# A change to a kernel

A Trainium2 kernel in Tile for eight cores. Each change is traced through the code before it is run; then its result is given, and at the end why.

## The inputs

From the reference program:

~~~python
D_MODEL = 1024
BATCH = 1
SEQ = 256
DEPTH = 2
CHUNK = 64
MIX_WIDTH = D_MODEL
RWKV_HEADS = 8
RWKV_HEAD_DIM = 64
RWKV_WIDTH = RWKV_HEADS * RWKV_HEAD_DIM
DECAY_LORA = 64
ICL_LORA = 64
GATE_LORA = 128
RWKV_IN = 3 * RWKV_WIDTH + DECAY_LORA + ICL_LORA + GATE_LORA
RET_HEADS = 4
RET_QK_DIM = 64
RET_V_DIM = 128
RET_QK_WIDTH = RET_HEADS * RET_QK_DIM
RET_V_WIDTH = RET_HEADS * RET_V_DIM
RET_IN = 2 * RET_QK_WIDTH + 2 * RET_V_WIDTH
PROJ_WIDTH = RWKV_IN + RET_IN
D_FF = 2816
ROPE_BASE = 10000.0
NORM_EPS = 1e-6
LN_X_EPS = 64e-5
kernel_name = "hybrid_rwkv7_retnet_macaron_trunk"
_drawn_inputs = setup_float32
def setup_float32(seed: int = 0) -> dict:
    key = jax.random.key(0)
    ks = jax.random.split(key, 32)
    f32 = jnp.float32
    def nrm(k, shape, scale):
        return jax.random.normal(k, shape, f32) * scale
    decay_speed = -7.0 + 5.0 * jnp.linspace(0.0, 1.0, RWKV_WIDTH, dtype=f32) ** 0.85 + 0.5
    return {
        "x": nrm(ks[0], (BATCH, SEQ, D_MODEL), 1.0),
        "ffn1_norm": 1.0 + nrm(ks[1], (DEPTH, D_MODEL), 0.1),
        "ffn1_w_gate": nrm(ks[2], (DEPTH, D_MODEL, D_FF), D_MODEL ** -0.5),
        "ffn1_w_up": nrm(ks[3], (DEPTH, D_MODEL, D_FF), D_MODEL ** -0.5),
        "ffn1_w_down": nrm(ks[4], (DEPTH, D_FF, D_MODEL), D_FF ** -0.5),
        "mix_norm": 1.0 + nrm(ks[5], (DEPTH, D_MODEL), 0.1),
        "w_in": nrm(ks[6], (DEPTH, D_MODEL, PROJ_WIDTH), D_MODEL ** -0.5),
        "shift_mu": jax.random.uniform(ks[7], (DEPTH, RWKV_IN), f32),
        "w0": decay_speed[None, :] + nrm(ks[8], (DEPTH, RWKV_WIDTH), 0.1),
        "w_lora_up": nrm(ks[9], (DEPTH, DECAY_LORA, RWKV_WIDTH), 0.1),
        "a0": nrm(ks[10], (DEPTH, RWKV_WIDTH), 0.1),
        "a_lora_up": nrm(ks[11], (DEPTH, ICL_LORA, RWKV_WIDTH), 0.5 * ICL_LORA ** -0.5),
        "g_lora_up": nrm(ks[12], (DEPTH, GATE_LORA, RWKV_WIDTH), GATE_LORA ** -0.5),
        "k_k": 0.85 + nrm(ks[13], (DEPTH, RWKV_WIDTH), 0.05),
        "k_a": 1.0 + nrm(ks[14], (DEPTH, RWKV_WIDTH), 0.05),
        "r_k": nrm(ks[15], (DEPTH, RWKV_HEADS, RWKV_HEAD_DIM), 0.1),
        "ln_x_w": 1.0 + nrm(ks[16], (DEPTH, RWKV_WIDTH), 0.1),
        "ln_x_b": nrm(ks[17], (DEPTH, RWKV_WIDTH), 0.01),
        "w_out": nrm(ks[18], (DEPTH, MIX_WIDTH, D_MODEL), MIX_WIDTH ** -0.5),
        "ffn2_norm": 1.0 + nrm(ks[19], (DEPTH, D_MODEL), 0.1),
        "ffn2_w_gate": nrm(ks[20], (DEPTH, D_MODEL, D_FF), D_MODEL ** -0.5),
        "ffn2_w_up": nrm(ks[21], (DEPTH, D_MODEL, D_FF), D_MODEL ** -0.5),
        "ffn2_w_down": nrm(ks[22], (DEPTH, D_FF, D_MODEL), D_FF ** -0.5),
        "final_norm": 1.0 + nrm(ks[23], (D_MODEL,), 0.1),
    }
def setup_float32(seed=0):
    import zlib
    import numpy as np
    out = dict(_drawn_inputs(seed))
    spreads = {}
    factors = {'k_k': 3.041, 'ln_x_b': 8.0}
    for name, (base, spread) in spreads.items():
        noise = np.random.default_rng([zlib.crc32(name.encode()), seed]).standard_normal(out[name].shape)
        drawn = base * np.exp(spread * noise) if base else spread * noise
        out[name] = __import__('jax').numpy.asarray(drawn.astype(out[name].dtype))
    for name, factor in factors.items():
        out[name] = (out[name] * factor).astype(out[name].dtype)
    return out
def setup_inputs():
    return {k: jnp.asarray(v).astype(jnp.bfloat16) for k, v in setup_float32(0).items()}
~~~

## The kernel

This version passes the check below. Parts that the changes do not touch are left out, as marked.

~~~python
import math
import numpy as np
import ml_dtypes
import concourse.bass as bass
from concourse import mybir
BF = mybir.dt.bfloat16
F32 = mybir.dt.float32
A = mybir.AluOpType
AF = mybir.ActivationFunctionType
G = [list(range(8))]
AX = ("core_a", "core_b", "hbm")
CDEC = 0.5 * math.exp(-0.5)
def input_shard_spec():
    v = (None, AX)
    return {
        "ffn1_w_gate": (None, None, AX), "ffn1_w_up": (None, None, AX), "ffn1_w_down": (None, None, AX),
        "ffn2_w_gate": (None, None, AX), "ffn2_w_up": (None, None, AX), "ffn2_w_down": (None, None, AX),
        "w_out": (None, None, AX), "mix_norm": v, "ffn2_norm": v, "final_norm": (AX,),
        "w0": v, "a0": v, "k_k": v, "k_a": v, "ln_x_w": v, "ln_x_b": v, "r_k": (None, AX, None),
        "w_lora_up": (None, None, AX), "a_lora_up": (None, None, AX), "g_lora_up": (None, None, AX),
    }
def _consts():
# ... lines 23 to 78 left out
def kernel(tc, ins, outs):
    nc = tc.nc
    with (
        tc.sbuf_pool(name="sb", bufs=1) as sb,
        tc.sbuf_pool(name="tmp", bufs=1) as tp,
        tc.psum_pool(name="ps", bufs=1) as pp,
        nc.allow_low_precision(reason="bf16 operands, fp32 accumulation"),
        tc.manual_schedule(engines={mybir.EngineType.Activation, mybir.EngineType.PE, mybir.EngineType.DVE,
                                    mybir.EngineType.Pool}),
    ):
        Kern(tc, ins, outs, sb, tp, pp).run()
class Kern:
    def __init__(self, tc, ins, outs, sb, tp, pp):
        self.tc, self.nc, self.ins, self.outs = tc, tc.nc, ins, outs
        self.sb, self.tp, self.pp = sb, tp, pp
    def ps(self, name):
        return self.pp.tile([128, 512], F32, name=name, tag="ps", bufs=4)
    def pl(self, name):
        return self.pp.tile([128, 512], F32, name=name, tag="lw", bufs=4)
    def mm(self, out, lhsT, rhs, start=True, stop=True):
        return self.nc.tensor.matmul(out, lhsT=lhsT, rhs=rhs, start=start, stop=stop, skip_group_check=True)
    def act(self, out, in_, f, **kw):
        return self.nc.scalar.activation(out, in_, f, **kw)
    def tt(self, out, a, b, op=A.mult):
        return self.nc.vector.tensor_tensor(out, a, b, op=op)
    def ts(self, out, a, s1, s2=None, op0=A.mult, op1=None):
        if op1 is None:
            return self.nc.vector.tensor_scalar(out, a, s1, None, op0=op0)
        return self.nc.vector.tensor_scalar(out, a, s1, s2, op0=op0, op1=op1)
    def stt(self, out, a, s, b, op0, op1):
        return self.nc.vector.scalar_tensor_tensor(out, a, s, b, op0=op0, op1=op1)
    def run(self):
        nc, sb, ins = self.nc, self.sb, self.ins
        sy, ac, gp = nc.sync, nc.scalar, nc.gpsimd
# ... lines 113 to 116 left out
        xin = sb.tile([128, 2, 1024], BF, name="xin", tag="io")
        for h in range(2):
            sy.dma_start(out=xin[:, h, :], in_=ins["x"][0][h * 128:(h + 1) * 128, :])
        self.cst = sb.tile([128, big.shape[1]], BF, name="cst")
        ac.dma_start(out=self.cst[:, 0:128], in_=cdram[:, 0:128])
        g1r = sb.tile([8, 128], BF, name="g1r")
# ... lines 123 to 128 left out
        xo = sb.tile([128, 2, 128], BF, name="xo")
# ... lines 130 to 135 left out
        pr_ = sb.tile([24, 64], BF, name="prows")
# ... lines 137 to 139 left out
        gr = sb.tile([7, 128], BF, name="gr")
# ... lines 141 to 150 left out
        lwr = sb.tile([128, 2, 2, 128], BF, name="lwr")
# ... lines 152 to 156 left out
        self.glu = sb.tile([128, 2, 64], BF, name="glu")
        sm.append((self.glu[:], ins["g_lora_up"][:, :, :].rearrange("l k c -> k l c")))
        self.dec = sb.tile([128, 384], BF, name="dec")
# ... lines 160 to 170 left out
        self.fing = sb.tile([128, 128], BF, name="fing")
        self.chunk(self.dec[0:1, 0:1], self.dec[:], ddram[bass.ds(pid // 2, 1), :, :].rearrange("o p c -> (o p) c"))
        self.lq = self.lq[:6] + self.lq[-1:] + self.lq[6:-1]
        self.epsn = sb.tile([128, 1], F32, name="epsn")
        gp.memset(self.epsn[:], 1e-6)
        self.epsx = sb.tile([128, 1], F32, name="epsx")
        gp.memset(self.epsx[:], 64e-5)
        self.lnh = sb.tile([128, 1], F32, name="lnh")
        gp.memset(self.lnh[:], math.log(0.5))
        self.ones = sb.tile([128, 128], F32, name="ones")
        gp.memset(self.ones[:], 1.0)
        self.oneb = sb.tile([8, 128], BF, name="oneb")
        gp.memset(self.oneb[:], 1.0)
        self.xg = [sb.tile([128, 8, 258], BF, name=f"xg{i}") for i in range(3)]
        for t in self.xg:
            gp.memset(t[:, :, 0:2], 0.0)
        self.xg = self.xg + self.xg
        self.ssq = {i: sb.tile([8, 514], BF, name=f"ssq{i}") for i in (1, 4)}
        self.sst = {i: [sb.tile([128, 8, 1], F32, name=f"sst{i}{h}") for h in range(2)] for i in (2, 3, 5)}
        self.mhalf = sb.tile([128, 1], F32, name="mhalf")
        gp.memset(self.mhalf[:], -0.5)
        self.deferred = []
        self.s1 = [sb.tile([1, 514], BF, name=f"s1{i}") for i in range(2)]
        for t in self.s1:
            gp.memset(t[:], 0.0)
        self.hb = [[sb.tile([128, 3, 128], BF, name=f"hb{j}{h}") for h in range(2)] for j in range(2)]
# ... lines 197 to 199 left out
        self.hall = [[(sb.tile([128, 8, 256], BF, name=f"hall{i}_{h}a"), sb.tile([128, 8, 128], BF, name=f"hall{i}_{h}b"))
                      for h in range(2)] for i in range(2)]
        self.hall = self.hall + self.hall
        self.mxr = [sb.tile([128, 8, 128], BF, name=f"mxr{i}") for i in range(2)]
        self.mxw = [sb.tile([128, 8, 128], BF, name=f"mxw{i}") for i in range(2)]
        self.fin = [sb.tile([128, 8, 65], F32, name=f"fin{h}") for h in range(2)]
# ... lines 206 to 213 left out
        self.xhi = sb.tile([128, 256], BF, name="xhi")
        self.xlo = sb.tile([128, 256], BF, name="xlo")
        gp.memset(self.xlo[:], 0.0)
        self.RB = sb.tile([128, 257], F32, name="RB")
        self.RQ = sb.tile([128, 256], F32, name="RQ")
        self.RT = sb.tile([128, 129], F32, name="RT")
# ... lines 220 to 244 left out
    def prep(self, gr):
        nc, sb = self.nc, self.sb
        eye = self.c("eye")
        p = self.ps("pprm")
        self.mm(p[:, 0:7], gr[:], eye[0:7, 0:7])
        self.gs = sb.tile([128, 7], F32, name="gs")
        self.ts(self.gs[:], p[:, 0:7], 1.0)
        self.mugd = self.gs[:, 5:7]
        for i in (0, 1, 4):
            self.ts(self.gs[:, i:i + 1], self.gs[:, i:i + 1], 0.5)
    def prep2(self, pr_, lwr):
        nc, sb = self.nc, self.sb
# ... lines 257 to 260 left out
        self.vec = v = sb.tile([128, 12, 2], F32, name="vec")
        self.ts(v[:], p2[:, 0:24].rearrange("p (i l) -> p i l", l=2), 1.0)
        self.vd = sb.tile([128, 6, 2], F32, name="vd")
# ... lines 264 to 268 left out
        self.lw = sb.tile([128, 2, 3, 128], BF, name="lw")
        self.brk = sb.tile([128, 2, 128], BF, name="brk")
        self.cen = sb.tile([128, 2, 2, 128], BF, name="cen2")
# ... lines 272 to 279 left out
    def c(self, k):
        a, b = self.off[k]
        return self.cst[:, a:b]
    def chunk(self, gate, out, in_):
        def go(gated):
            if gated and gate is not None:
                self.nc.gpsimd.memset(gate, 0.0)
            self.nc.sync.dma_start(out=out, in_=in_)
        self.lq.append(go)
    def ld(self, n, gated=True):
        for _ in range(min(n, len(self.lq))):
            self.lq.pop(0)(gated)
    def load_gu(self, l, w, step=4):
        t = self.sb.tile([128, 8 * 704 + 64], BF, name=f"wgu{l}{w}", tag="wgu", bufs=2)
        v = t[:, 0:5632].rearrange("p (k c) -> p k c", k=8)
        self.nc.gpsimd.memset(t[:, 5632:], 0.0)
        for k in range(0, 8, step):
            for i, n in enumerate(("gate", "up")):
                src = self.ins[f"ffn{w}_w_{n}"][l].rearrange("(k p) c -> p k c", p=128)
                o = k * 704 + i * 352
                self.chunk(t[0:1, o:o + 1], v[:, k:k + step, i * 352:(i + 1) * 352], src[:, k:k + step, :])
        return t
    def load_wd(self, l, w):
        t = self.sb.tile([128, 8, 3, 128], BF, name=f"wd{l}{w}", tag="wd", bufs=2)
        src = self.ins[f"ffn{w}_w_down"][l].rearrange("(r j) c -> r j c", r=8)
        for r in (0, 4):
            self.chunk(t[0:1, r, 0, 0:1], t[0:117, r:r + 4].rearrange("p r b c -> p r (b c)"),
                       src[r:r + 4, 0:351, :].rearrange("r (p b) c -> p r (b c)", b=3))
        self.chunk(None, t[117:118, :, 0, :], src[:, 351:352, :].rearrange("r o c -> o r c"))
        return t
    def load_win(self, l):
        pid = self.pid
        t = self.sb.tile([128, 8, 768], BF, name=f"win{l}", tag="win", bufs=2)
        src = self.ins["w_in"][l].rearrange("(k p) c -> p k c", p=128)
        hd = pid // 2
        def dm(o, n, s):
            self.chunk(t[0:1, 0, o:o + 1], t[:, :, o:o + n], src[:, :, s])
# ... lines 317 to 325 left out
    def load_wo(self, l):
        w = self.sb.tile([128, 8, 128], BF, name=f"wow{l}", tag="wow", bufs=2)
        r = self.sb.tile([128, 8, 128], BF, name=f"wor{l}", tag="wor", bufs=2)
        src = self.ins["w_out"][l]
        for h in range(2):
            pr = slice(h * 64, h * 64 + 64)
            self.chunk(w[h * 64:h * 64 + 1, 0, 0:1], w[pr], src[0:512, :].rearrange("(r q) d -> q r d", q=64))
            self.chunk(r[h * 64:h * 64 + 1, 0, 0:1], r[pr], src[512:1024, :].rearrange("(r q) d -> q r d", q=64))
        return w, r
    def bcast(self, dst, src, pat):
        cc = self.cc
        sem = cc.sems[self.nsem]
        self.nsem += 1
        inc = cc.remote_dma_broadcast_einops(dst, src, remote_sem=sem, repeat=pat)
        cc.wait_inc(sem, inc, acquire=[dst])
    def startup(self, xin, xo, g1r):
        nc, sb = self.nc, self.sb
        ident = self.c("eye")
        g1f = sb.tile([128, 8], F32, name="g1f")
        wm = sb.tile([128, 256], BF, name="warm")
# ... lines 346 to 353 left out
        junk = sb.tile([128, 1024], BF, name="junk")
        ssqt = sb.tile([128, 2], F32, name="ssqt")
        xg = self.xg[0]
        for h in range(2):
            for j in range(2):
                p = self.pp.tile([128, 512], BF, name="pst", tag="ps", bufs=4)
# ... lines 360 to 373 left out
        for h in range(2):
            m = sb.tile([128, 1], F32, name=f"mean0{h}")
# ... lines 376 to 378 left out
    def own_x(self):
        p = self.pp.tile([128, 256], BF, name="pst", tag="ps", bufs=4)
        for h in range(2):
            self.nc.tensor.transpose(p[:, h * 128:(h + 1) * 128], self.xo[:, h, :], self.c("eye"))
        self.ts(self.xhi[:], p[:], 1.0)
    def norm_R(self, h, m):
        r = self.tp.tile([128, 1], F32, name=f"rst{h}")
        self.nc.gpsimd.tensor_tensor(r[:], m, self.mhalf[:], op=A.pow)
        d = self.tp.tile([128, 128], F32, name=f"dgr{h}")
        self.ts(d[:], self.c("eye"), r[:])
        p = self.ps("psR")
        self.mm(p[:, 0:128], self.ones[:, :], d[:])
        self.act(self.RB[:, 1 + h * 128:129 + h * 128], p[:, 0:128], AF.Copy)
    def sum_m(self, xi, h):
        m = self.tp.tile([128, 1], F32, name=f"msum{h}")
        self.nc.vector.reduce_sum(m[:], self.sst[xi][h][:], axis=mybir.AxisListType.XY)
        return m[:]
    def send_x(self, hs, ps, s, gi, xo):
# ... lines 397 to 399 left out
        for h, p in zip(hs, ps):
            xs = tp.tile([128, 128], BF, name=f"xs{h}")
            self.ts(xs[:], p, self.gs[:, gi:gi + 1])
            self.bcast(self.xg[xo][:, :, 2 + h * 128:130 + h * 128], xs[:], "R p c -> S p R c")
        for h, p in zip(hs, ps):
            sq = tp.tile([128, 128], BF, name=f"sq{h}")
            self.act(sq[:], p, AF.Square, scale=s)
            sqs.append(sq)
        def rest():
            for h, p, sq in zip(hs, ps, sqs):
                q = self.ps("psq")
                if to_ffn:
                    self.mm(q[:, 0:1], sq[:], self.c("onec"))
                    sm = tp.tile([128, 1], F32, name=f"smt{h}")
# ... lines 414 to 428 left out
    def run_deferred(self):
        d, self.deferred = self.deferred, []
        for fn in d:
            fn()
    def ffn(self, fi, wgu, wd, xi, xo, gi, first=False, last=False, prep=None, loads=0):
        nc, tp = self.nc, self.tp
        xg = self.xg[xi]
        MB = (118, 117, 117)
        w = lambda k, b, t: wgu[:, k * 704 + t * 352 + b:k * 704 + t * 352 + b + 382:3]
        def gu(p, b, h, t, k):
            self.mm(p[:, 0:128], w(k, b, t), xg[:, k, 2 + h * 128:130 + h * 128], start=(k == 0), stop=(k == 7))
        R = lambda M, h: self.RB[:M, 1 + h * 128:129 + h * 128]
        def ev1(p, b, h):
            M = MB[b]
            t1 = tp.tile([128, 128], BF, name="t1", bufs=3)
            self.tt(t1[:M], p[:M, 0:128], R(M, h))
            sl = tp.tile([128, 128], BF, name="sil", bufs=3)
            self.act(sl[:M], t1[:M], AF.Silu)
            return sl
        def ev2(p, sl, b, h):
            M = MB[b]
            rs = tp.tile([128, 128], F32, name="rs", bufs=2)
            self.tt(rs[:M], sl[:M], R(M, h))
            hb = self.hb[fi % 2][h]
            self.tt(hb[:M, b, :], p[:M, 0:128], rs[:M])
            if b == 1:
                self.bcast(self.hall[fi][h][0][:118], hb[:118, 0:2, :].rearrange("p b c -> p (b c)"), "R p c -> S p R c")
            elif b == 2:
                self.bcast(self.hall[fi][h][1][:117], hb[:117, 2, :], "R p c -> S p R c")
        PG, PU = [None] * 3, [None] * 3
# ... lines 459 to 485 left out
        GB, UB, SB = [None] * 3, [None] * 3, [None] * 3
        def gB(b):
            GB[b] = self.ps(f"pg{b}")
            for k in range(8):
                gu(GB[b], b, 1, 0, k)
        def uB(b):
            UB[b] = self.pl(f"pu{b}")
            for k in range(8):
                gu(UB[b], b, 1, 1, k)
# ... lines 495 to 515 left out
        for h in range(2):
            pd = self.ps(f"pd{h}")
            sl = slice(h * 128, h * 128 + 128)
            if first and h == 1:
                self.warm(20, pd)
            if not first:
                self.mm(pd[:, 0:128], self.c("eye2"), self.xhi[:, sl], start=True, stop=False)
                self.mm(pd[:, 0:128], self.c("eye2"), self.xlo[:, sl], start=False, stop=False)
            for b in range(3):
                M = MB[b]
# ... lines 526 to 533 left out
            if h == 0:
                pend = rest
            else:
                self.deferred.append(rest)
    def hsl(self, fi, h, b, M, r):
        a, c = self.hall[fi][h]
        return c[:M, r, :] if b == 2 else a[:M, r, b * 128:b * 128 + 128]
    def final(self, fi, wd):
        nc, tp, sb = self.nc, self.tp, self.sb
        for h in range(2):
            pd = self.pl(f"pd{h}")
            payf = sb.tile([128, 65], F32, name=f"pay{h}")
            pay = payf[:].bitcast(BF)
            sl = slice(h * 128, h * 128 + 128)
            self.mm(pd[:, 0:128], self.xhi[:, sl], self.c("eye2"), start=True, stop=False)
            self.mm(pd[:, 0:128], self.xlo[:, sl], self.c("eye2"), start=False, stop=False)
            for b in range(3):
                M = 118 if b == 0 else 117
                for r in range(8):
                    self.mm(pd[:, 0:128], self.hsl(fi, h, b, M, r), wd[:M, r, b, :], start=False,
                            stop=(b == 2 and r == 7))
            self.tt(pay[:, 0:128], pd[:, 0:128], self.fing[:])
            jk = tp.tile([128, 128], BF, name="jk")
            self.act(jk[:], pd[:, 0:128], AF.Square, scale=0.5, accum_out=payf[:, 64:65])
            self.bcast(self.fin[h][:], payf[:], "R p c -> S p R c")
        o = sb.tile([128, 2, 8, 128], BF, name="o", tag="io")
        for h in range(2):
            fv = self.fin[h][:].bitcast(BF)
            st = sb.tile([128, 1], F32, name=f"st{h}")
            nc.vector.reduce_sum(st[:], self.fin[h][:, :, 64:65], axis=mybir.AxisListType.XY)
            l2 = sb.tile([128, 1], F32, name=f"l2{h}")
            self.act(l2[:], st[:], AF.Ln, scale=1.0 / 1024, bias=self.epsn[:])
            rr = sb.tile([128, 1], F32, name=f"rr{h}")
            self.act(rr[:], l2[:], AF.Exp, scale=-0.5, bias=self.lnh[:])
            self.ts(o[:, h, 0:5, :], fv[:, 0:5, 0:128], rr[:])
            self.act(o[:, h, 5:8, :], fv[:, 5:8, 0:128], AF.Copy, scale=rr[:])
            nc.sync.dma_start(out=self.outs[0][0][h * 128:(h + 1) * 128, :],
                              in_=o[:, h].rearrange("p r c -> p (r c)"))
    def fill(self, n):
        while self.fq and n > 0:
            c, fn = self.fq.pop(0)
            fn()
            n -= c
    def warm(self, n, p=None):
        p = p if p is not None else self.wb
        for _ in range(n):
            self.mm(p[:, 384:512], self.wm[:, 0:128], self.wm[:, 0:128], start=False, stop=True)
    def mixer(self, l, win, wo, xi, xo, gi):
        nc, tp = self.nc, self.tp
        gp = nc.gpsimd
        xg = self.xg[xi]
        V = lambda i: self.vec[:, i, l:l + 1]
        VD = lambda i: self.vd[:, i, l:l + 1]
        wow, wor = wo
        f = lambda n, sh, dt=BF: tp.tile(sh, dt, name=n)
        HP = [slice(0, 64), slice(64, 128)]
        v2 = lambda t: t[:].rearrange("p (c t) -> p c t", c=2)
        eye64, lev, mg = self.c("eye64"), self.c("lev"), self.c("maskg")
        def proj(p, col, ks):
            for k in ks:
                for h in range(2):
                    self.mm(p[HP[h], 0:129], win[:, k, col:col + 64], xg[:, k, 1 + 128 * h:130 + 128 * h],
                            start=(k == 0), stop=(k == 7))
        def mulR(name, p):
            a = f("sa_" + name, [128, 129])
            self.tt(a[:], p[:, 0:129], self.RT[:])
            return a
        def shift(name, a, mu, eng=None):
            d = f("sd_" + name, [128, 128])
            (eng or nc.vector).tensor_tensor(d[:], a[:, 0:128], a[:, 1:129], op=A.subtract)
            s = f("ss_" + name, [128, 128])
            self.stt(s[:], d[:], mu, a[:, 1:129], A.mult, A.add)
            return s
        gau = f("gau", [128, 257])
        qku = f("qku", [128, 256])
        rv = f("rv", [128, 256])
        pgd = self.ps("pgdA")
        for k in range(8):
            self.mm(pgd[:, 0:129], win[:, k, 128:256], xg[:, k, 1:130], start=(k == 0), stop=(k == 7))
        self.run_deferred()
        self.ld(18 if l == 0 else 4)
        self.act(gau[:, 0:129], pgd[:, 0:129], AF.Copy)
        def retA():
            pqk = self.ps("pqkA")
            for k in range(8):
                self.mm(pqk[:, 0:128], win[:, k, 448:576], xg[:, k, 2:130], start=(k == 0), stop=(k == 7))
            prv = self.ps("prvA")
            for k in range(8):
                self.mm(prv[:, 0:128], xg[:, k, 2:130], win[:, k, 576:704], start=(k == 0), stop=(k == 7))
            self.act(qku[:, 0:128], pqk[:, 0:128], AF.Copy)
            self.act(rv[:, 0:128], prv[:, 0:128], AF.Copy)
        if l == 1:
            retA()
        if self.p2:
            self.p2()
        p_wd = self.pl("p_wd")
        proj(p_wd, 0, range(0, 3))
        pR = self.ps("psR")
# ... lines 632 to 637 left out
        lnt = f("lnt", [128, 129], F32)
        self.act(lnt[:], pR[:, 0:129], AF.Ln, scale=1.0 / 1024, bias=self.epsn[:])
        self.act(self.RT[:], lnt[:], AF.Exp, scale=-0.5)
        nc.scalar.preload_act_table_set("exp_and_others")
        p_k = self.pl("p_k")
        proj(p_k, 320, range(8))
        a_wd = mulR("wd", p_wd)
        s_wd = shift("wd", a_wd, V(7))
        tw = f("tw", [128, 128])
        self.act(tw[:], s_wd[:], AF.Tanh)
        for pq_ in HP:
            gp.tensor_copy(self.RB[pq_, 0:129], self.RT[0:64, :])
            gp.tensor_copy(self.RB[pq_, 129:257], self.RT[64:128, 1:129])
        p_ad = self.pl("p_ad")
        proj(p_ad, 64, range(8))
        p_r = self.pl("p_r")
        proj(p_r, 256, range(8))
        pz = self.ps("pz")
        self.mm(pz[:, 0:128], self.lw[:, l, 0, :], tw[:])
        self.wb = None
        self.ret_fill(l, win, xg, gau, qku, rv, V, mulR, proj)
        T = self.T
        self.fill(8)
        a_k = mulR("k", p_k)
        d_k = f("sd_k", [128, 128])
        self.tt(d_k[:], a_k[:, 0:128], a_k[:, 1:129], A.subtract)
        a_ad = mulR("ad", p_ad)
        s_k = f("ss_k", [128, 128])
        self.stt(s_k[:], d_k[:], V(9), a_k[:, 1:129], A.mult, A.add)
        th = f("th", [128, 128], F32)
        self.act(th[:], pz[:, 0:128], AF.Tanh, scale=0.5, bias=VD(0))
        kk = f("kk", [128, 128])
        self.ts(kk[:], s_k[:], V(2))
        ei = f("ei", [128, 2, 65])
        ksq = f("ksq", [128, 129])
        gp.memset(ei[:, :, 0:1], 1.0)
        gp.memset(ksq[:, 0:1], 0.0)
        gp.tensor_tensor(ksq[:, 1:129], kk[:], kk[:], op=A.mult)
        gp.tensor_copy(self.RQ[0:64, :], self.RB[0:64, 1:257])
        gp.tensor_tensor(self.RQ[64:128, :], self.RB[64:128, 1:257], self.RB[64:128, 1:257], op=A.mult)
        if l == 0:
            self.ld(4)
        cs = f("cs", [128, 128], F32)
        for c in range(2):
            sl = slice(c * 64, c * 64 + 64)
            nc.vector.tensor_tensor_scan(cs[:, sl], th[:, sl], self.ones[:, 0:64], 0.0, op0=A.add, op1=A.add)
        a_r = mulR("r", p_r)
        d_r = f("sd_r", [128, 128])
        gp.tensor_tensor(d_r[:], a_r[:, 0:128], a_r[:, 1:129], op=A.subtract)
        pa = self.ps("pa")
        self.mm(pa[:, 0:128], self.lw[:, l, 1, :], a_ad[:, 1:129], start=True, stop=False)
        self.mm(pa[:, 0:128], self.lw[:, l, 2, :], a_ad[:, 0:128], start=False, stop=True)
        self.fill(16 if l == 0 else 8)
        pq = self.ps("pq")
        self.mm(pq[:, 0:2], ksq[:, 1:129], self.c("bmc"))
        self.mm(pq[:, 2:4], ksq[:, 0:128], self.c("bmc"))
        en = f("en", [128, 2, 64])
        dcy = f("dcy", [128, 2], F32)
        csv = cs[:].rearrange("p (c t) -> p c t", c=2)
        ta = f("ta", [128, 128])
        self.act(ta[:], pa[:, 0:128], AF.Tanh, scale=0.5, bias=VD(1))
        self.act(ei[:, :, 1:65], csv, AF.Exp, scale=-CDEC)
        self.act(en[:], csv, AF.Exp, scale=CDEC)
        km = f("km", [128, 128])
        self.act(km[:], ta[:], AF.Identity, scale=VD(2), bias=VD(3))
        self.act(dcy[:], csv[:, :, 63], AF.Exp, scale=-CDEC)
        KR = f("KR", [128, 2, 2, 64])
        BK = f("BK", [128, 2, 2, 64])
        b2 = f("b2", [128, 128])
        lam = f("lam", [128, 4], F32)
        self.ts(lam[:], pq[:, 0:4], -2e-24, op0=A.min)
        nc.vector.reciprocal(lam[:], lam[:])
        self.stt(b2[:], ta[:], 1.0, kk[:], A.add, A.mult)
        self.tt(KR[:, 0], v2(kk), ei[:, :, 0:64])
        self.tt(BK[:, 0], v2(b2), en[:])
        self.fill(8)
        if l == 0:
            self.fill(8)
        PG = [self.ps(f"pgram{h}") for h in range(2)]
        CP = HP
        for h in range(2):
            for c in range(2):
                self.mm(PG[h][CP[c], 0:64], BK[HP[h], 0, c, :], KR[HP[h], 0, c, :])
                self.mm(PG[h][CP[c], 256:320], KR[HP[h], 0, c, :], BK[HP[h], 0, c, :])
        fl = lambda t, i: t[:, i].rearrange("p c t -> p (c t)")
        ptm = self.ps("ptm")
        self.mm(ptm[:, 0:128], fl(BK, 0), self.c("eye"))
        self.mm(ptm[:, 256:384], fl(KR, 0), self.c("eye"))
        ZW = [[None] * 6 for _ in range(2)]
        for h in range(2):
            zw = f(f"ZW{h}0", [128, 128])
            self.stt(zw[:, 0:64], PG[h][:, 256:320], lam[:, 2 + h:3 + h], lev[:, 0:64], A.mult, A.mult)
            self.stt(zw[:, 64:128], PG[h][:, 0:64], lam[:, h:h + 1], mg[:, 0:64], A.mult, A.mult)
            ZW[h][0] = zw
        Zc = lambda h, i, c: ZW[h][i][CP[c], 0:64]
        Wc = lambda h, i, c: ZW[h][i][CP[c], 64:128]
        PTW = [self.pl(f"ptw{h}") for h in range(2)]
        def initT(h):
            for c in range(2):
                self.mm(PTW[h][CP[c], 0:64], Wc(h, 0, c), eye64[CP[c]], start=True, stop=False)
                self.mm(PTW[h][CP[c], 64:128], eye64[CP[c]], Wc(h, 0, c), start=False, stop=False)
        def hopT(i, h):
            n = 128 if i < 4 else 64
            for c in range(2):
                self.mm(PTW[h][CP[c], 0:64], Wc(h, i, c), Zc(h, i, c), start=False, stop=True)
            if i < 4:
                for c in range(2):
                    self.mm(PTW[h][CP[c], 64:128], Zc(h, i, c), Wc(h, i, c), start=False, stop=True)
            zw = f(f"ZW{h}{i + 1}", [128, 128])
            self.tt(zw[:, 0:n], PTW[h][:, 0:n], lev[:, 64 + i * 128:64 + i * 128 + n])
            ZW[h][i + 1] = zw
        PY = [None, None]
        Y = [f(f"Y{h}", [128, 128]) for h in range(2)]
        def hopY(i, h):
            for c in range(2):
                self.mm(PY[h][CP[c], 0:128], Zc(h, i, c), Y[h][CP[c], :], start=False, stop=True)
            Yn = f(f"Y{h}", [128, 128])
            self.act(Yn[:], PY[h][:, 0:128], AF.Copy)
            Y[h] = Yn
        for h in range(2):
            self.act(Y[h][:, 0:64], ptm[:, h * 64:h * 64 + 64], AF.Copy, scale=lam[:, h:h + 1])
        s_r = f("ss_r", [128, 128])
        self.stt(s_r[:], d_r[:], V(10), a_r[:, 1:129], A.mult, A.add)
        self.tt(KR[:, 1], v2(s_r), ei[:, :, 1:65])
        self.fill(4)
        for h in range(2):
            initT(h)
            hopT(0, h)
        self.fill(3)
        for h in range(2):
            for c in range(2):
                self.mm(PG[h][CP[c], 64:128], BK[HP[h], 0, c, :], KR[HP[h], 1, c, :])
        for h in range(2):
            self.stt(Y[h][:, 64:128], PG[h][:, 64:128], lam[:, h:h + 1], mg[:, 64:128], A.mult, A.mult)
        kh = f("kh", [128, 128])
        self.tt(kh[:], s_k[:], km[:])
        T["kh"], T["s_r"] = kh, s_r
        if l == 0:
            self.ld(3)
        else:
            self.ld(5)
        for h in range(2):
            hopT(1, h)
        self.tt(BK[:, 1], v2(kh), en[:])
        def hopY0(h):
            PY[h] = self.pl(f"pY{h}")
            for c in range(2):
                self.mm(PY[h][CP[c], 0:128], eye64[CP[c]], Y[h][CP[c], :], start=True, stop=False)
            hopY(0, h)
# ... lines 787 to 790 left out
        for h in range(2):
            for c in range(2):
                self.mm(PG[h][CP[c], 128:256], BK[HP[h], 1, c, :], KR[HP[h], :, c, :])
        self.mm(ptm[:, 128:256], fl(BK, 1), self.c("eye"))
        GK = [f(f"GK{h}", [128, 128]) for h in range(2)]
        for h in range(2):
            self.tt(GK[h][:], PG[h][:, 128:256], mg[:, 128:256])
        tm = f("tm", [128, 3, 128])
        self.act(tm[:, 0:2], ptm[:, 128:384].rearrange("p (i c) -> p i c", i=2), AF.Copy)
        for h in range(2):
            hopY(1, h)
        self.fill(8 if l == 0 else 4)
        for h in range(2):
            hopT(3, h)
        for h in range(2):
            hopY(2, h)
        self.fill(5)
        for h in range(2):
            hopT(4, h)
        for h in range(2):
            hopY(3, h)
        a_v = T["a_v"]
        ptv = self.ps("ptv")
        self.mm(ptv[:, 0:128], a_v[:, 1:129], self.cen[:, l, 0, :], start=True, stop=False)
        self.mm(ptv[:, 0:128], a_v[:, 0:128], self.cen[:, l, 1, :], start=False, stop=True)
        self.ts(tm[:, 2], ptv[:, 0:128], 1.0)
        self.fill(4)
        for h in range(2):
            hopY(4, h)
        ktok = lambda c, h: tm[CP[c], 0, HP[h]]
        Ktok = lambda c, h: tm[CP[c], 1, HP[h]]
        Vtok = lambda c, h: tm[CP[c], 2, HP[h]]
        pav = self.ps("pav")
        for h in range(2):
            for c in range(2):
                self.mm(pav[CP[c], h * 64:h * 64 + 64], GK[h][CP[c], 0:64], Vtok(c, h))
        av = f("av", [128, 2, 64])
        self.ts(av[:], pav[:, 0:128].rearrange("p (h c) -> p h c", h=2), 1.0)
        AV = lambda c, h: av[CP[c], h, :]
        self.fill(3)
        for h in range(2):
            hopY(5, h)
        self.fill(2)
        Q = lambda c, h: Y[h][CP[c], 0:64]
        E = lambda c, h: Y[h][CP[c], 64:128]
        OY = [None, None]
        def initOY(c):
            p = self.pl(f"pOY{c}")
            for h in range(2):
                o = HP[h]
                fin = (c == 0 and h == 0)
                self.mm(p[o, 0:64], AV(c, h), E(c, h), start=True, stop=False)
                self.mm(p[o, 0:64], Vtok(c, h), GK[h][CP[c], 64:128], start=False, stop=fin)
            OY[c] = p
        initOY(1)
        hn = [0, 1, 1]
        p01 = self.pl("pS01")
        p2 = self.pl("pS2")
        PS = [p01, p01, p2]
        for ch in (1, 2, 0):
            h, c = ch // 2, ch % 2
            o = HP[hn[ch]]
            self.mm(PS[ch][o, 0:64], Q(c, h), AV(c, h), start=True, stop=False)
            self.mm(PS[ch][o, 0:64], ktok(c, h), Vtok(c, h), start=False, stop=(ch == 0))
        MF = [None, None]
        for c in (1, 0):
            pm = self.ps(f"pmf{c}")
            for h in range(2):
                self.mm(pm[HP[h], 0:128], Ktok(c, h), Y[h][CP[c], :])
            MF[c] = pm
        initOY(0)
        pe1 = f("pe1", [128, 1], F32)
        gp.tensor_copy(pe1[64:128, :], dcy[0:64, 1:2])
        Ms, Fs = [None, None], [None, None]
        decs = [dcy[0:64, 0:1], pe1[64:128, :], dcy[64:128, 0:1]]
        S = [f(f"S{ch}", [128, 64]) for ch in range(3)]
        def stS(ch):
            o = HP[hn[ch]]
            self.ts(S[ch][o, :], PS[ch][o, 0:64], decs[ch])
        def stM(ch):
            o = HP[hn[ch]]
            nx = ch + 1
            self.mm(PS[nx][HP[hn[nx]], 0:64], Ms[nx % 2][o, :], S[ch][o, :], start=False, stop=True)
        def stO(ch):
            o = HP[hn[ch]]
            self.mm(OY[(ch + 1) % 2][o, 0:64], S[ch][o, :], Fs[(ch + 1) % 2][o, :], start=False, stop=True)
        def addM(c):
            Ms[c] = f(f"Ms{c}", [128, 64])
            self.tt(Ms[c][:], MF[c][:, 0:64], eye64, A.add)
        def addF(c):
            Fs[c] = f(f"Fs{c}", [128, 64])
            self.tt(Fs[c][:], MF[c][:, 64:128], KR[:, 1, c, :], A.add)
        stS(0)
        addM(1)
        stM(0)
        addM(0)
        addF(1)
        stO(0)
        stS(1)
        stM(1)
        addF(0)
        stO(1)
        stS(2)
        self.warm(6, T["po"])
        stO(2)
        self.warm(4, T["po"])
        self.fill(100)
        pms, u0, g1, g2 = self.rout
        nc.scalar.preload_act_table_set("natural_log_exp_and_others")
        ysq = f("ysq", [128, 128])
        ug = f("ug", [128, 128], F32)
        lm = f("lm", [128, 128], F32)
        pv = self.ps("pv")
        for c in range(2):
            sl = slice(c * 64, c * 64 + 64)
            self.act(ysq[:, sl], OY[c][:, 0:64], AF.Square)
        self.mm(pv[:, 0:128], self.c("b64"), ysq[:])
        self.act(lm[:], pms[:, 0:128], AF.Ln, bias=self.epsn[:])
        lv = f("lv", [128, 128], F32)
        self.act(lv[:], pv[:, 0:128], AF.Ln, bias=self.epsx[:])
        rm = f("rm", [128, 128], F32)
        self.act(rm[:], lm[:], AF.Exp, scale=-0.5, bias=self.lnh[:])
        rl = f("rl", [128, 128], F32)
        self.act(rl[:], lv[:], AF.Exp, scale=-0.5)
        for c in range(2):
            sl = slice(c * 64, c * 64 + 64)
            self.tt(ug[:, sl], OY[c][:, 0:64], g1[:, sl])
        mr = f("mr", [128, 128])
        self.tt(mr[:], u0[:], rm[:])
        self.bcast(self.mxr[l][:], mr[:], "R p c -> S p R c")
        un = f("un", [128, 128], F32)
        self.tt(un[:], ug[:], rl[:])
        mw = f("mw", [128, 128])
        self.tt(mw[:], un[:], g2[:], A.add)
        self.bcast(self.mxw[l][:], mw[:], "R p c -> S p R c")
        pw = self.ps("pwarm")
        for _ in range(30):
            self.mm(pw[:, 0:128], self.wm[:, 0:128], self.wm[:, 0:128])
        pds = [self.pl("pd0"), self.pl("pd1")]
        for h in range(2):
            sl = slice(h * 128, h * 128 + 128)
            self.mm(pds[h][:, 0:128], self.c("eye"), self.xhi[:, sl], start=True, stop=False)
            self.mm(pds[h][:, 0:128], self.c("eye"), self.xlo[:, sl], start=False, stop=False)
# ... lines 934 to 940 left out
    def ret_fill(self, l, win, xg, gau, qku, rv, V, mulR, proj):
        nc, tp, gp = self.nc, self.tp, self.nc.gpsimd
        f = lambda n, sh, dt=BF: tp.tile(sh, dt, name=n)
        self.T = T = {}
        q = self.fq
        P = lambda fn: q.append((1, fn))
        add = lambda fn: q.append((0, fn))
        def new(k, t):
            T[k] = t
            return t
        def mmk(key, sl, lw, rhs, mids={}):
            def one(k):
                if k == 0:
                    new(key, self.ps(key))
                self.wb = T[key]
                self.mm(T[key][sl], lw(k), rhs(k), start=(k == 0), stop=(k == 7))
            for k in range(8):
                if k in mids:
                    mids[k]()
                P(lambda k=k: one(k))
        hh = (slice(0, 128), slice(0, 128))
        if l == 0:
            mmk("pqkA", hh, lambda k: win[:, k, 448:576], lambda k: xg[:, k, 2:130])
            mmk("prvA", hh, lambda k: xg[:, k, 2:130], lambda k: win[:, k, 576:704],
                {4: lambda: add(lambda: self.act(qku[:, 0:128], T["pqkA"][:, 0:128], AF.Copy))})
        mmk("pqkB", hh, lambda k: win[:, k, 448:576], lambda k: xg[:, k, 130:258],
            {4: lambda: add(lambda: self.act(rv[:, 0:128], T["prvA"][:, 0:128], AF.Copy))} if l == 0 else {})
        def m1():
            add(lambda: self.act(qku[:, 128:256], T["pqkB"][:, 0:128], AF.Copy))
            add(lambda: gp.tensor_tensor(new("qk", f("qk", [128, 256]))[:], qku[:], self.RQ[:], op=A.mult))
            add(lambda: gp.tensor_tensor(new("r1", f("r1", [128, 256]))[:], T["qk"][:], self.c("cos"), op=A.mult))
        mmk("pgdB", hh, lambda k: win[:, k, 128:256], lambda k: xg[:, k, 130:258], {4: m1})
        def m2():
            add(lambda: self.act(gau[:, 129:257], T["pgdB"][:, 0:128], AF.Copy))
            add(lambda: gp.tensor_tensor(new("ga", f("ga", [128, 257]))[:], gau[:], self.RB[:, 0:257], op=A.mult))
            add(lambda: gp.tensor_tensor(new("gd_", f("gd_", [128, 256]))[:], T["ga"][:, 0:256], T["ga"][:, 1:257], op=A.subtract))
        mmk("prvB", hh, lambda k: xg[:, k, 130:258], lambda k: win[:, k, 576:704], {4: m2})
        def vone(k):
            if k == 0:
                new("p_v", self.ps("p_v"))
            self.wb = T["p_v"]
            proj(T["p_v"], 384, [k])
        for k in range(8):
            if k == 2:
                add(lambda: self.act(rv[:, 128:256], T["prvB"][:, 0:128], AF.Copy))
            P(lambda k=k: vone(k))
        P(lambda: self.mm(new("prt", self.ps("prt"))[:, 0:256], self.c("perm"), T["qk"][:]))
        add(lambda: new("a_v", mulR("v", T["p_v"])))
        add(lambda: self.stt(new("gsf", f("gsf", [128, 256]))[:], T["gd_"][:], self.mugd[:, l:l + 1], T["ga"][:, 1:257], A.mult, A.add))
        add(lambda: gp.tensor_tensor(new("rkp", f("rkp", [128, 128]))[:], T["s_r"][:], T["kh"][:], op=A.mult))
        def m3():
            add(lambda: self.act(new("tg", f("tg", [128, 256]))[:], T["gsf"][:], AF.Tanh, scale=0.5))
            add(lambda: self.tt(new("r2", f("r2", [128, 256]))[:], T["prt"][:, 0:256], self.c("sin")))
            add(lambda: gp.tensor_tensor(new("sdv", f("sdv", [128, 128]))[:], T["a_v"][:, 0:128], T["a_v"][:, 1:129], op=A.subtract))
        def m4():
            add(lambda: self.tt(new("qr", f("qr", [64, 256]))[:], T["r1"][0:64, :], T["r2"][0:64, :], A.add))
            add(lambda: self.tt(new("kr", f("kr", [64, 256]))[:], T["r1"][64:128, :], T["r2"][64:128, :], A.add))
        mmk("prg", (slice(0, 64), slice(0, 256)), lambda k: win[:, k, 704:768], lambda k: xg[:, k, 2:258], {1: m3, 4: m4})
        def sc1():
            p = new("psc", self.ps("psc"))
            self.mm(p[:, 0:256], T["kr"][:, 0:128], T["qr"][:])
        P(sc1)
        P(lambda: self.mm(T["psc"][:, 256:384], T["kr"][:, 128:256], T["qr"][:, 128:256]))
        add(lambda: self.act(new("rgu", f("rgu", [64, 256]))[:], T["prg"][0:64, 0:256], AF.Copy))
        add(lambda: gp.tensor_tensor(new("rgp", f("rgp", [64, 256]))[:], T["rgu"][:], self.RB[0:64, 1:257], op=A.mult))
        add(lambda: self.ts(new("sg", f("sg", [128, 256]))[:], T["tg"][:], 0.5, 0.5, op0=A.mult, op1=A.add))
        P(lambda: self.mm(new("pb", self.ps("pb"))[:, 0:128], self.brk[:, l, :], T["rkp"][:]))
        add(lambda: self.tt(new("sc", f("sc", [128, 384]))[:], T["psc"][:, 0:384], self.dec[:]))
        def gate():
            p = new("pgg", self.ps("pgg"))
            for h in range(2):
                self.mm(p[h * 64:h * 64 + 64, 0:128], self.glu[:, l, :], T["sg"][:, h * 128:h * 128 + 128])
        P(gate)
        add(lambda: self.stt(new("sv", f("sv", [128, 128]))[:], T["sdv"][:], V(11), T["a_v"][:, 1:129], A.mult, A.add))
        add(lambda: self.act(new("gg", f("gg", [128, 128]))[:], T["pgg"][:, 0:128], AF.Copy))
        add(lambda: self.tt(new("bv", f("bv", [128, 128]))[:], T["pb"][:, 0:128], T["sv"][:]))
        def outp():
            p = new("po", self.ps("po"))
            self.mm(p[:, 0:256], rv[:, 0:128], T["sc"][:, 0:256], start=True, stop=False)
            self.mm(p[:, 128:256], rv[:, 128:256], T["sc"][:, 256:384], start=False, stop=True)
        P(outp)
        add(lambda: self.act(new("rgt", f("rgt", [64, 256]))[:], T["rgp"][:], AF.Tanh, scale=0.5))
        add(lambda: self.act(new("osq", f("osq", [128, 256]))[:], T["po"][:, 0:256], AF.Square))
        add(lambda: self.act(new("g1", f("g1", [128, 128]))[:], T["gg"][:], AF.Copy, scale=V(5)))
        add(lambda: self.stt(new("sgl", f("sgl", [64, 256]))[:], T["rgt"][:], 1.0, T["rgp"][:], A.add, A.mult))
        def ms():
            p = new("pms", self.ps("pms"))
            for h in range(2):
                self.mm(p[h * 64:h * 64 + 64, 0:128], self.c("m128"), T["osq"][:, h * 128:h * 128 + 128])
        P(ms)
        def gated():
            u0 = new("u0", f("u0", [128, 128]))
            for h in range(2):
                sl = slice(h * 128, h * 128 + 128)
                self.tt(u0[h * 64:h * 64 + 64, :], T["po"][0:64, sl], T["sgl"][:, sl])
        add(gated)
        add(lambda: self.stt(new("g2", f("g2", [128, 128]))[:], T["bv"][:], V(6), T["gg"][:], A.add, A.mult))
        def done():
            self.rout = (T["pms"], T["u0"], T["g1"], T["g2"])
        add(done)
~~~

## The check

Each version is built for the chip and then run in the instruction-level simulator with its race detector on. The run must end, and the outputs must be finite and agree with the reference within bounds. A version can fail by a data race, a semaphore race, a deadlock, NaN or inf, wrong values, a read of memory that it has not written, or a refusal by the build. The simulator fills memory that was never written with NaN and refuses most reads of bytes that still belong to an earlier tile. Tile gives a tile its slot at its first write; tiles of one tag take their slots in the order in which the code first writes them, while other ready work may be reordered; a deadlock over slots is found when the kernel is built. The race detector takes semaphore waits and drains, with what follows from them, as order. Queue order serves between TensorE's matmuls and transposes, except in the row-tile case below; on another engine it does not order a compute instruction's write after an earlier compute instruction's read, whatever the distance. It also counts as data races, when nothing orders them, two engines on one PSUM bank and 32-partition quadrant, reads included; two matmuls from different row tiles of one tiling mode into one bank and quadrant; and two Pool instructions in which different Q7 cores both read or both write the same 16 partitions, the cores being counted from each operand's start partition. A wait on an engine's compute instruction covers its earlier compute instructions. Most reads of SBUF or PSUM bytes last written under another tensor's name are refused, padding included.

## Change 1, to the kernel above

~~~diff
--- before.py
+++ after.py
@@ -687,10 +687,6 @@
         pa = self.ps("pa")
         self.mm(pa[:, 0:128], self.lw[:, l, 1, :], a_ad[:, 1:129], start=True, stop=False)
         self.mm(pa[:, 0:128], self.lw[:, l, 2, :], a_ad[:, 0:128], start=False, stop=True)
-        self.fill(16 if l == 0 else 8)
-        pq = self.ps("pq")
-        self.mm(pq[:, 0:2], ksq[:, 1:129], self.c("bmc"))
-        self.mm(pq[:, 2:4], ksq[:, 0:128], self.c("bmc"))
         en = f("en", [128, 2, 64])
         dcy = f("dcy", [128, 2], F32)
         csv = cs[:].rearrange("p (c t) -> p c t", c=2)
@@ -698,18 +694,22 @@
         self.act(ta[:], pa[:, 0:128], AF.Tanh, scale=0.5, bias=VD(1))
         self.act(ei[:, :, 1:65], csv, AF.Exp, scale=-CDEC)
         self.act(en[:], csv, AF.Exp, scale=CDEC)
+        self.fill(16 if l == 0 else 8)
+        pq = self.ps("pq")
+        self.mm(pq[:, 0:2], ksq[:, 1:129], self.c("bmc"))
+        self.mm(pq[:, 2:4], ksq[:, 0:128], self.c("bmc"))
         km = f("km", [128, 128])
         self.act(km[:], ta[:], AF.Identity, scale=VD(2), bias=VD(3))
         self.act(dcy[:], csv[:, :, 63], AF.Exp, scale=-CDEC)
         KR = f("KR", [128, 2, 2, 64])
         BK = f("BK", [128, 2, 2, 64])
         b2 = f("b2", [128, 128])
+        self.stt(b2[:], ta[:], 1.0, kk[:], A.add, A.mult)
+        self.tt(KR[:, 0], v2(kk), ei[:, :, 0:64])
+        self.tt(BK[:, 0], v2(b2), en[:])
         lam = f("lam", [128, 4], F32)
         self.ts(lam[:], pq[:, 0:4], -2e-24, op0=A.min)
         nc.vector.reciprocal(lam[:], lam[:])
-        self.stt(b2[:], ta[:], 1.0, kk[:], A.add, A.mult)
-        self.tt(KR[:, 0], v2(kk), ei[:, :, 0:64])
-        self.tt(BK[:, 0], v2(b2), en[:])
         self.fill(8)
         if l == 0:
             self.fill(8)
@@ -756,14 +756,14 @@
             Y[h] = Yn
         for h in range(2):
             self.act(Y[h][:, 0:64], ptm[:, h * 64:h * 64 + 64], AF.Copy, scale=lam[:, h:h + 1])
+        self.fill(12)
         s_r = f("ss_r", [128, 128])
         self.stt(s_r[:], d_r[:], V(10), a_r[:, 1:129], A.mult, A.add)
         self.tt(KR[:, 1], v2(s_r), ei[:, :, 1:65])
-        self.fill(4)
         for h in range(2):
             initT(h)
             hopT(0, h)
-        self.fill(3)
+        self.fill(5)
         for h in range(2):
             for c in range(2):
                 self.mm(PG[h][CP[c], 64:128], BK[HP[h], 0, c, :], KR[HP[h], 1, c, :])
@@ -799,12 +799,12 @@
         self.act(tm[:, 0:2], ptm[:, 128:384].rearrange("p (i c) -> p i c", i=2), AF.Copy)
         for h in range(2):
             hopY(1, h)
-        self.fill(8 if l == 0 else 4)
+        self.fill(2)
         for h in range(2):
             hopT(3, h)
         for h in range(2):
             hopY(2, h)
-        self.fill(5)
+        self.fill(1)
         for h in range(2):
             hopT(4, h)
         for h in range(2):
@@ -814,7 +814,7 @@
         self.mm(ptv[:, 0:128], a_v[:, 1:129], self.cen[:, l, 0, :], start=True, stop=False)
         self.mm(ptv[:, 0:128], a_v[:, 0:128], self.cen[:, l, 1, :], start=False, stop=True)
         self.ts(tm[:, 2], ptv[:, 0:128], 1.0)
-        self.fill(4)
+        self.fill(1)
         for h in range(2):
             hopY(4, h)
         ktok = lambda c, h: tm[CP[c], 0, HP[h]]
@@ -827,10 +827,10 @@
         av = f("av", [128, 2, 64])
         self.ts(av[:], pav[:, 0:128].rearrange("p (h c) -> p h c", h=2), 1.0)
         AV = lambda c, h: av[CP[c], h, :]
-        self.fill(3)
+        self.fill(1)
         for h in range(2):
             hopY(5, h)
-        self.fill(2)
+        self.fill(1)
         Q = lambda c, h: Y[h][CP[c], 0:64]
         E = lambda c, h: Y[h][CP[c], 64:128]
         OY = [None, None]
@@ -859,6 +859,7 @@
                 self.mm(pm[HP[h], 0:128], Ktok(c, h), Y[h][CP[c], :])
             MF[c] = pm
         initOY(0)
+        self.warm(3, OY[1])
         pe1 = f("pe1", [128, 1], F32)
         gp.tensor_copy(pe1[64:128, :], dcy[0:64, 1:2])
         Ms, Fs = [None, None], [None, None]
@@ -886,14 +887,14 @@
         addM(0)
         addF(1)
         stO(0)
+        self.warm(2, OY[1])
         stS(1)
         stM(1)
         addF(0)
         stO(1)
         stS(2)
-        self.warm(6, T["po"])
+        self.warm(2, OY[1])
         stO(2)
-        self.warm(4, T["po"])
         self.fill(100)
         pms, u0, g1, g2 = self.rout
         nc.scalar.preload_act_table_set("natural_log_exp_and_others")
@@ -975,34 +976,36 @@
             add(lambda: gp.tensor_tensor(new("ga", f("ga", [128, 257]))[:], gau[:], self.RB[:, 0:257], op=A.mult))
             add(lambda: gp.tensor_tensor(new("gd_", f("gd_", [128, 256]))[:], T["ga"][:, 0:256], T["ga"][:, 1:257], op=A.subtract))
         mmk("prvB", hh, lambda k: xg[:, k, 130:258], lambda k: win[:, k, 576:704], {4: m2})
+        add(lambda: self.act(rv[:, 128:256], T["prvB"][:, 0:128], AF.Copy))
         def vone(k):
             if k == 0:
-                new("p_v", self.ps("p_v"))
-            self.wb = T["p_v"]
+                new("p_v", self.pl("p_v"))
             proj(T["p_v"], 384, [k])
         for k in range(8):
-            if k == 2:
-                add(lambda: self.act(rv[:, 128:256], T["prvB"][:, 0:128], AF.Copy))
             P(lambda k=k: vone(k))
+        def rgone(k):
+            if k == 0:
+                new("prg", self.pl("prg"))
+            self.mm(T["prg"][0:64, 0:256], win[:, k, 704:768], xg[:, k, 2:258], start=(k == 0), stop=(k == 7))
+        for k in range(8):
+            P(lambda k=k: rgone(k))
+            if k == 4:
+                add(lambda: new("a_v", mulR("v", T["p_v"])))
         P(lambda: self.mm(new("prt", self.ps("prt"))[:, 0:256], self.c("perm"), T["qk"][:]))
-        add(lambda: new("a_v", mulR("v", T["p_v"])))
+        add(lambda: self.act(new("rgu", f("rgu", [64, 256]))[:], T["prg"][0:64, 0:256], AF.Copy))
+        add(lambda: gp.tensor_tensor(new("sdv", f("sdv", [128, 128]))[:], T["a_v"][:, 0:128], T["a_v"][:, 1:129], op=A.subtract))
+        add(lambda: self.tt(new("r2", f("r2", [128, 256]))[:], T["prt"][:, 0:256], self.c("sin")))
+        add(lambda: gp.tensor_tensor(new("rgp", f("rgp", [64, 256]))[:], T["rgu"][:], self.RB[0:64, 1:257], op=A.mult))
+        add(lambda: gp.tensor_tensor(new("rkp", f("rkp", [128, 128]))[:], T["s_r"][:], T["kh"][:], op=A.mult))
+        add(lambda: self.tt(new("qr", f("qr", [64, 256]))[:], T["r1"][0:64, :], T["r2"][0:64, :], A.add))
+        add(lambda: self.tt(new("kr", f("kr", [64, 256]))[:], T["r1"][64:128, :], T["r2"][64:128, :], A.add))
         add(lambda: self.stt(new("gsf", f("gsf", [128, 256]))[:], T["gd_"][:], self.mugd[:, l:l + 1], T["ga"][:, 1:257], A.mult, A.add))
-        add(lambda: gp.tensor_tensor(new("rkp", f("rkp", [128, 128]))[:], T["s_r"][:], T["kh"][:], op=A.mult))
-        def m3():
-            add(lambda: self.act(new("tg", f("tg", [128, 256]))[:], T["gsf"][:], AF.Tanh, scale=0.5))
-            add(lambda: self.tt(new("r2", f("r2", [128, 256]))[:], T["prt"][:, 0:256], self.c("sin")))
-            add(lambda: gp.tensor_tensor(new("sdv", f("sdv", [128, 128]))[:], T["a_v"][:, 0:128], T["a_v"][:, 1:129], op=A.subtract))
-        def m4():
-            add(lambda: self.tt(new("qr", f("qr", [64, 256]))[:], T["r1"][0:64, :], T["r2"][0:64, :], A.add))
-            add(lambda: self.tt(new("kr", f("kr", [64, 256]))[:], T["r1"][64:128, :], T["r2"][64:128, :], A.add))
-        mmk("prg", (slice(0, 64), slice(0, 256)), lambda k: win[:, k, 704:768], lambda k: xg[:, k, 2:258], {1: m3, 4: m4})
+        add(lambda: self.act(new("tg", f("tg", [128, 256]))[:], T["gsf"][:], AF.Tanh, scale=0.5))
         def sc1():
             p = new("psc", self.ps("psc"))
             self.mm(p[:, 0:256], T["kr"][:, 0:128], T["qr"][:])
         P(sc1)
         P(lambda: self.mm(T["psc"][:, 256:384], T["kr"][:, 128:256], T["qr"][:, 128:256]))
-        add(lambda: self.act(new("rgu", f("rgu", [64, 256]))[:], T["prg"][0:64, 0:256], AF.Copy))
-        add(lambda: gp.tensor_tensor(new("rgp", f("rgp", [64, 256]))[:], T["rgu"][:], self.RB[0:64, 1:257], op=A.mult))
         add(lambda: self.ts(new("sg", f("sg", [128, 256]))[:], T["tg"][:], 0.5, 0.5, op0=A.mult, op1=A.add))
         P(lambda: self.mm(new("pb", self.ps("pb"))[:, 0:128], self.brk[:, l, :], T["rkp"][:]))
         add(lambda: self.tt(new("sc", f("sc", [128, 384]))[:], T["psc"][:, 0:384], self.dec[:]))
~~~

### Trace

**Step 1. The hunks in order.**
- Hunk 1 moves `self.fill(16 if l == 0 else 8)` and both `pq` matmuls (tag `ps`, K=128, columns 0:2 and 2:4) below the `ta`, `ei` and `en` activations. It also puts `b2`, `KR[:, 0]` and `BK[:, 0]` ahead of `lam` on VectorE.
- Hunk 2 adds `self.fill(12)` before `s_r`, removes `fill(4)`, and changes `fill(3)` to `fill(5)`.
- Hunks 3, 4 and 5 shrink the later fills to 2, 1, 1, 1, 1.
- Hunks 6 and 7 point the warm matmuls at `OY[1]` columns 384:512 (tag `lw`) instead of `T["po"]` (tag `ps`), with counts 3, 2, 2.
- Hunk 8 moves `p_v` and `prg` from tag `ps` to tag `lw`, puts `prg` before `prt`, and reorders the zero-cost entries.

**Step 2. Contents of the fill queue after the change.** Costs of 1 come from `P`, costs of 0 from `add`. For l=0: pqkA 1–8, prvA 9–16, pqkB 17–24, pgdB 25–32, prvB 33–40, p_v 41–48, prg 49–56, prt 57, sc1 58, second psc matmul 59, pb 60, gate 61, outp 62, ms 63. For l=1 the first sixteen are absent, so p_v is 25–32, prg 33–40, prt 41, ms 47.

`while self.fq and n > 0` stops as soon as n reaches 0, so zero-cost entries behind the last counted one wait for the next call.

**Step 3. Where each printed fill stops.** l=0: 8, 24, 32, 40, 52, 57, 59, 60, 61, 62, 63. l=1: 8, 16, 24, 36, 41, 43, 44, 45, 46, 47. In both layers `fill(12)` covers all of p_v and prg k=0..3. `fill(5)` runs prg k=4, then `a_v`, then k=5..7, then prt, and stops. The entry directly behind prt, `new("rgu", ...)`, is therefore left for `fill(2)`. Lines 787 to 790 are left out and stand between these two fills.

**Step 4. Are the dictionary entries there in time?** `rkp` needs `T["s_r"]` and `T["kh"]`, which are set after `fill(5)`; `rkp` lies behind prt and runs no earlier than the following fill. `a_v = T["a_v"]` is read before `ptv`, and `a_v` was made in `fill(5)`. `prt` needs `T["qk"]`, made in m1, long before. `qr` and `kr` follow `r1` and `r2` and precede sc1. No missing key appears.

**Step 5. Moved `pq`, `lam`, `b2`.** `ksq` is written on Pool before either position. `lam` still precedes its first users, the two `stt` into `zw`. `b2` reads `ta` and `kk`, and `BK[:, 0]` reads `en`; all were written earlier under those names. This closes.

**Step 6. Tag `ps`, four slots.** First writes from `pa` on, l=0: pa, prvA, pqkB, pq, pgdB, prvB, pgram0, pgram1, ptm, prt, psc, ptv, pb, pgg, pav, po, pms, pmf1, pmf0.
- At ptm the live ones are prvB, pgram0, pgram1, ptm: four.
- prvB is freed by the `rv[:, 128:256]` copy at the head of `fill(12)`, so prt fits.
- pgram ends with `GK` and ptm with `tm`, both before `fill(2)` writes psc. prt ends with `r2`, earlier in that fill.
- pb's reader `bv` and pgg's reader `gg` precede outp in the queue.
- po, pms, pmf1, pmf0 make four, and pmf is read by `addM` and `addF` before pv.

This tag closes on the printed lines.

**Step 7. Tag `lw`, four slots: does it hold the two newcomers?** `tag="lw", bufs=4`. A slot is given at first write, so the place of `PTW = [self.pl(...)]` does not count; `initT` does. The order is p_wd, p_k, p_ad, p_r, then in `fill(12)` p_v and prg, then ptw0 and ptw1, then pY0 and pY1.
- p_v takes a slot freed by an earlier projection (`a_wd` has read p_wd).
- prg takes another (`a_k` has read p_k).
- ptw0 and ptw1 follow p_ad and p_r, read by `a_ad` and `a_r`.

At this point p_v, prg, ptw0 and ptw1 hold all four.

**Step 8. Which of these are free when pY0 and pY1 come?** p_v's only reader is `mulR("v", T["p_v"])`, run in `fill(5)`; its slot can go to pY0. ptw0 and ptw1 are accumulated into and read by every `hopT`, the last being `hopT(4, h)`, so both stay live. prg's only reader is the ScalarE copy `self.act(new("rgu", ...), T["prg"][0:64, 0:256], AF.Copy)`, issued in the fill after `fill(5)`. On printed lines that is `fill(2)`, which stands after `hopY(1, h)` for both heads.

pY1 is first written in `hopY0(1)` by `self.mm(PY[h][CP[c], 0:128], eye64[CP[c]], ...)`. It must come before `hopY(1, 1)`, which uses `PY[1]`. At that write prg, ptw0, ptw1 and pY0 are live, and pY1 would be a fifth.

**Step 9. Can pY0 give its slot up early, or `rgu` move up?** pY0 is used through `hopY(5, 0)`, so it cannot. ScalarE, TensorE, VectorE and Pool are named in `tc.manual_schedule`, so the written order of each is kept. ScalarE's order is `hopY(0, 1)` copy of `PY[1]`, then the `hopY(1, ...)` copies, then `rgu`.

The cycle is: the first pY1 matmul waits for prg's release; the release waits for `rgu`; `rgu` sits behind the copy of pY1; that copy waits for the pY1 matmul. The Trainium skill states that ScalarE's queue is strict FIFO, so the hardware would not lift `rgu` over it either.

**Step 10. Could the left-out lines break the cycle?** Only a fill standing before `hopY0(1)` would. Those four lines must also hold `hopY0` and `hopT(2, ...)` for both heads, since `hopY(1)` and `hopT(3)` need them. The printed fills add up to exactly 63 and 47, with the stops on entry borders, which leaves no apparent share for another. The lines remain unseen, so this is a small remaining doubt.

Before the change neither p_v nor prg was in `lw`. ptw0, ptw1, pY0 and pY1 were then exactly four.

**Step 11. Warm matmuls on `OY[1]`.** `self.warm(3, OY[1])` follows `initOY(1)`, so the tile has its slot. Columns 384:512 are read by nobody; the tails read `OY[c][:, 0:64]`. `start=False` clears no bits, so the partial sums in columns 0:64 stay. The last warm stands before `stO(2)` and before the Square reads. Nothing here fails first.

**Step 12. Weighing.** Data order, keys and tag `ps` hold. Tag `lw` needs five live tiles (prg, ptw0, ptw1, pY0, pY1) with four slots, and the release of prg lies behind the use of pY1 on ScalarE. This does not depend on timing, and a slot cycle is found while the kernel is built. The forecast is a deadlock; the doubt lies only in lines 787 to 790.

Verdict before the run: it deadlocks (chance of passing: 7 in 100).

### Result

The version deadlocked.

~~~text
concourse.bass_interp.DeadlockException: Deadlock detected!
Tile pY1_979 (needed by I-980, InstMatmult from kernel.py::99) is waiting for a slot of tag 'lw' of pool 'ps' (bufs=4); all of that tag's slots are held by pY0_972, prg_909, ptw0_885, ptw1_886.
Tile wd12_1845 (needed by I-2164, InstDMACopy from kernel.py::287) is waiting for a slot of tag 'wd' of pool 'sb' (bufs=2); all of that tag's slots are held by wd02_571, wd11_574.
If the tiles on a line above must be live at the same time, raise bufs= for their tag or give some of them another tag.
Core 0, ins I-981, InstMatmult from kernel.py::99 deadlocked waiting for instruction I-980, InstMatmult from kernel.py::99 to start in instruction I-981
Core 0, ins I-982, InstMatmult from kernel.py::99 deadlocked waiting for instruction I-981, InstMatmult from kernel.py::99 to start in instruction I-982
Core 0, ins I-985, InstActivation from kernel.py::101 deadlocked waiting for instruction I-982, InstMatmult from kernel.py::99 to complete in instruction I-985
Core 0, ins I-985, InstActivation from kernel.py::101 deadlocked waiting for instruction I-983, InstMatmult from kernel.py::99 to complete in instruction I-985
Core 0, ins I-988, InstMatmult from kernel.py::99 deadlocked waiting for instruction I-987, InstMatmult from kernels/tile_own_5f45ee
~~~

## Trying a fix

Steps 8 and 9 found this: `pY1_979` waits for tag `lw`, bufs=4, held by `pY0_972`, `prg_909`, `ptw0_885` and `ptw1_886`. The `wd12_1845` wait likely only follows. `rgu` must release `prg` before `pY1`; queued ahead of prt, it falls inside `fill(5)` in both layers.

~~~diff
--- before.py
+++ after.py
@@ -992,6 +992,6 @@
             if k == 4:
                 add(lambda: new("a_v", mulR("v", T["p_v"])))
+        add(lambda: self.act(new("rgu", f("rgu", [64, 256]))[:], T["prg"][0:64, 0:256], AF.Copy))
         P(lambda: self.mm(new("prt", self.ps("prt"))[:, 0:256], self.c("perm"), T["qk"][:]))
-        add(lambda: self.act(new("rgu", f("rgu", [64, 256]))[:], T["prg"][0:64, 0:256], AF.Copy))
         add(lambda: gp.tensor_tensor(new("sdv", f("sdv", [128, 128]))[:], T["a_v"][:, 0:128], T["a_v"][:, 1:129], op=A.subtract))
         add(lambda: self.tt(new("r2", f("r2", [128, 256]))[:], T["prt"][:, 0:256], self.c("sin")))
~~~

`fill(5)` now runs prg k=4, `a_v`, k=5 to 7, `rgu` and prt, so p_v and prg are both released before the pY tiles: ptw0, ptw1, pY0 and pY1 make four. No fill stop moves and tag `ps` is untouched. The remaining risk is a race that the deadlock hid, for instance around the reordered Pool entries or the warm matmuls on `OY[1]`. That risk is modest beside a closed slot count. Chance of passing: 84 in 100.

The patched version passed the check.

The run confirms that `rgu` ahead of prt breaks the slot cycle, and that the `wd12_1845` wait was a consequence. The hidden race that the forecast allowed for did not show; the patched version was not run on a chip. The patch cures the fault and keeps the change, and gives up only that ScalarE may take its next copies before `rgu`. Putting `prg` back in tag `ps` would instead undo part of the change.

## Why change 1 failed

A new tile of a full tag can first be written only after an earlier tile's last use, so that use must not stand behind work that needs the new tile. The rule comes from the code (slot count, fill loop, manual order), and the message confirms it. Before the change `p_v` and `prg` took their slots from tag `ps`, which left the four of `lw` to the hop tiles.

On a chip. The build stops while the instructions are being ordered, so no program exists and nothing reaches a chip.

The trace in hindsight. Steps 3, 8 and 9 decided it, and the message bears out the holders that step 8 derived.

Two details are false, though neither changes the verdict. Step 6 lists `ptv` before `pb`, but the `fill(1)` behind `hopY(2, h)` reaches `pb` (60 for l=0, 44 for l=1) before `ptv` is written; the tag still never needs more than four slots. Step 1 counts eight hunks where the diff has nine: its first covers two, so its later hunk numbers are one too low.

Step 10 partly rested on the left-out lines 787 to 790; the result settles that no fill there released `prg` in time. The trace named no second fault, and the patched version passed with the `OY[1]` warm matmuls that step 11 cleared and with the first writes of tag `ps` in the same order.

To carry over. When a tile moves to another PSUM tag in a manually ordered kernel, list that tag's live tiles at its own first write and at each later one, and check that the last use of the tile whose slot is needed does not stand behind work that needs the new tile, on its own engine or through what it waits for. Where a counted fill queue issues the reader, find which entry each call stops on, since zero-cost entries behind the last counted one stay queued.
